# A change to a kernel

A Trainium2 kernel in raw Bass. Each change is traced through the code before it is run; then its result is given, and at the end why.

## The inputs

From the reference program:

~~~python
D_MODEL = 1024
BATCH = 1
SEQ = 1024
DEPTH = 2
CTX_LEN = 256
GRID_W = 64
Q_BLOCK = 128
ROPE_BASE = 10000.0
EPS = 1e-6
GQA_HEADS = 8
GQA_KV_HEADS = 2
GQA_HEAD_DIM = 64
MLA_HEADS = 8
MLA_Q_RANK = 256
MLA_KV_RANK = 128
MLA_NOPE_DIM = 64
MLA_ROPE_DIM = 32
MLA_V_DIM = 64
ATTN_WIDTH = GQA_HEADS * GQA_HEAD_DIM + MLA_HEADS * MLA_V_DIM
ATTN_SPLITS = (GQA_HEADS * GQA_HEAD_DIM, GQA_KV_HEADS * GQA_HEAD_DIM, GQA_KV_HEADS * GQA_HEAD_DIM,
               MLA_Q_RANK, MLA_KV_RANK, MLA_ROPE_DIM, ATTN_WIDTH)
ATTN_IN = (GQA_HEADS + 2 * GQA_KV_HEADS) * GQA_HEAD_DIM + MLA_Q_RANK + MLA_KV_RANK + MLA_ROPE_DIM + ATTN_WIDTH
HY_WIDTH = D_MODEL
HY_ORDER = 2
HY_SHORT = 3
HY_BANDS = 16
HY_EMB = 1 + 2 * HY_BANDS
HY_FFN = 64
HY_FAST_DECAY = 0.3
HY_SLOW_DECAY = 1.5
HY_DECAY_TARGET = 1e-2
CONV_CH = D_MODEL // 2
CONV_WIDTH = 31
SB_HEADS = 8
SB_HEAD_DIM = 64
SB_WIDTH = SB_HEADS * SB_HEAD_DIM
EV_IN = 2 * CONV_CH + 3 * SB_WIDTH
EV_OUT_IN = CONV_CH + SB_WIDTH
def setup_inputs(seed=0):
    out = dict(first_inputs(seed))
    for name, value in second_inputs(seed + 1).items():
        if name != "x":
            out[name + "_2"] = value
    return out
def setup_inputs(seed=0):
    import zlib
    import numpy as np
    out = dict(_drawn_inputs(seed))
    spreads = {}
    factors = {'attn_q_norm': 5.718,
     'attn_k_norm': 7.489,
     'mla_q_norm': 6.615,
     'hy_conv_b': 17.534,
     'hy_freq': 4.135,
     'ev_dw_b_2': 3.386,
     'ev_ln_b_2': 4.556,
     'ev_q_g_2': 3.668,
     'ev_k_g_2': 5.114,
     'od_rg_b_2': 25.375,
     'od_ig_b_2': 8.0,
     'hy_ffn_b2': 3.209}
    for name, (base, spread) in spreads.items():
        noise = np.random.default_rng([zlib.crc32(name.encode()), seed]).standard_normal(out[name].shape)
        drawn = base * np.exp(spread * noise) if base else spread * noise
        out[name] = __import__('jax').numpy.asarray(drawn.astype(out[name].dtype))
    for name, factor in factors.items():
        out[name] = (out[name] * factor).astype(out[name].dtype)
    return out
~~~

## The kernel

This version passes the check below. Parts that the changes do not touch are left out, as marked.

~~~python
from contextlib import ExitStack
import math
import numpy as np
import concourse.bass as bass
from concourse import mybir
F32 = mybir.dt.float32
I32 = mybir.dt.int32
ALU = mybir.AluOpType
ACT = mybir.ActivationFunctionType
AX = mybir.AxisListType
P = 128
D = 1024
# ... lines 13 to 35 left out
def signals(n):
    return n + START
# ... lines 38 to 95 left out
class Projection:
    def __init__(self, nc, ctx):
# ... lines 98 to 103 left out
        self.x_in = [sem(f"x_in{s}") for s in range(2)]
        self.sems = [self.cols_in, self.heads_in, self.ukv_in] + self.kv_in + self.x_in
class Queries:
    def __init__(self, nc, ctx):
# ... lines 108 to 113 left out
        self.x_in = [sem(f"x_in{s}") for s in range(2)]
        self.sems = [self.cols_in, self.uq_in] + self.q_in + self.x_in
KV_CHUNKS = [(C_K, C_CKV), (C_CKV, C_GATE)]
Q_CHUNKS = [(0, QA), (C_GATE, C_GATE + NC), (C_GATE + NC, W_IN)]
def load_projection(sp, d, early):
    for s in range(2):
        sp.dma_start(early.x[:, s, :], d["ctx"][0][s * P:(s + 1) * P, :]).then_inc(early.x_in[s], 16)
# ... lines 121 to 129 left out
def load_queries(sp, d, early):
    load_rows(sp, d, early, 0)
    sp.dma_start(early.col_rows[2 * KT:, :], d["norm_w"][0].rearrange("(kt p) -> kt p", p=P)).then_inc(early.cols_in, 16)
    for s in range(2):
        sp.dma_start(early.x[:, s, :], d["x"][0][s * P:(s + 1) * P, :]).then_inc(early.x_in[s], 16)
# ... lines 135 to 143 left out
    S, Q = 2, MODS_AT_ONCE
# ... lines 145 to 269 left out
def attention_project(nc, tag, d, ident, src, n_tiles, key0, vec, with_queries, early, queries):
    S = 2
# ... lines 272 to 287 left out
    with ExitStack() as ctx:
# ... lines 289 to 312 left out
        cols_in, x_in, heads_in = mine_early.cols_in, mine_early.x_in, early.heads_in
# ... lines 314 to 349 left out
        with nc.Block() as block:
            @block.sync
            def _(sp):
                def load_x(n, s):
                    sp.wait_ge(normed, signals(n * S + (s + 1)))
                    at = bass.ds(n * (S * P) + s * P, P) if not isinstance(n, int) else slice((n * S + s) * P, (n * S + s + 1) * P)
                    sp.dma_start(x[:, s, :], src[at, :]).then_inc(x_in[s], 16)
# ... lines 357 to 426 left out
            def _(act):
                def square(n, s):
                    act.wait_ge(x_in[s], signals(n * 16 + 16))
# ... lines 430 to 949 left out
def three_parts(eng, n_tiles, front, ahead, middle, back, after, prepare=None):
# ... lines 951 to 1004 left out
def project_out(nc, tag, ident, src, gate, w, gain, resid, dst, final_w=None, norm=None, route=None, early=None, ahead=None):
    S = 2
    planes = len(src.shape) == 3
    with ExitStack() as ctx:
# ... lines 1009 to 1039 left out
        a_in, x_in = [sem(f"a_in{s}") for s in range(S)], [sem(f"x_in{s}") for s in range(S)]
# ... lines 1041 to 1046 left out
        with nc.Block() as block:
            @block.sync
            def _(sp):
# ... lines 1050 to 1058 left out
                def load_x(n, s):
                    sp.wait_ge(summed, signals(n * S + (s + 1)))
                    sp.dma_start(x[:, s, :], resid[rows_of(n, s), :]).then_inc(x_in[s], 16)
# ... lines 1062 to 1160 left out
            def _(dve):
# ... lines 1162 to 1172 left out
                def back(n, s):
# ... lines 1174 to 1181 left out
                    dve.wait_ge(x_in[s], signals(n * 16 + 16))
# ... lines 1183 to 2092 left out
        after, barred = sb("after", [P, P]), sb("barred", [P, P])
# ... lines 2094 to 2261 left out
def stage_recurrence(nc, d, ident, hT, gain, resid, dst, norm, route):
# ... lines 2263 to 2265 left out
    with ExitStack() as ctx:
# ... lines 2267 to 2278 left out
        px, py, pr, pi = (pb(n, [P, 2, NC]) for n in ("px", "py", "pr", "pi"))
# ... lines 2280 to 2307 left out
        x_in, stored = [sem(f"x_in{s}") for s in range(2)], [sem(f"stored{s}") for s in range(2)]
# ... lines 2309 to 2324 left out
        with nc.Block() as block:
            @block.sync
            def _(sp):
# ... lines 2328 to 2348 left out
                def load_x(n, s):
                    sp.wait_ge(summed, signals(n * 2 + (s + 1)))
                    sp.dma_start(x[:, s, :], resid[rows_of(n, s), :]).then_inc(x_in[s], 16)
# ... lines 2352 to 2515 left out
            def _(dve):
# ... lines 2517 to 2568 left out
                def add(t):
# ... lines 2570 to 2578 left out
                    dve.wait_ge(x_in[s], signals(16 * (t // 2) + 16))
# ... lines 2580 to 2620 left out
def moe_blocks(nc, d, tag, ident, layer, scores_in, dest, gate, tokens, vecs, owners, changes, w1, w3, w2, w_in, gain, resid,
               resid_rows, resid_in):
    S = 2
    with ExitStack() as ctx:
# ... lines 2625 to 2638 left out
        x_in = [sem(f"x_in{s}", software=True) for s in range(S)]
        token_ready, asked, turned, xT_act, xT_dve = (
            sem(n) for n in ("token_ready", "asked", "turned", "xT_act", "xT_dve"))
# ... lines 2642 to 2645 left out
        LAST = STEPS // S - 1
        def sequence(eng, first, step):
            first()
            with eng.Fori(0, LAST) as i:
                step(i, 1, True)
                step(i + 1, 0, True)
            step(LAST, 1, False)
        def before(n, s):
            return (n, 0) if s else (n - 1, 1)
        def after(n, s):
            return (n + 1, 0) if s else (n, 1)
        assert STEPS % S == 0 and S == 2
        ROUND = 1.5 * 2.0 ** 23
        GE = [P, TT, GROUPS, PER_GROUP]
        ROWS = TT * TOP
        rooms = [xT[:, :, :].rearrange("p k n -> p (k n)"), x[:, 0, :], hid[:, :], hidT[:, :, :].rearrange("p k n -> p (k n)")]
        left = [[0, KT * P], [0, D], [0, FF], [0, FF]]
        def carve(shape):
            n = math.prod(shape[1:])
            for room, at in zip(rooms, left):
                if at[0] + n <= at[1]:
                    flat = room[0:shape[0], at[0]:at[0] + n]
                    at[0] += n
                    if len(shape) == 2:
                        return flat
                    if len(shape) == 3:
                        return flat.rearrange("p (a b) -> p a b", b=shape[2])
                    return flat.rearrange("p (a b c) -> p a b c", b=shape[2], c=shape[3])
        bias, iota, earlier = carve([P, EXPERTS]), carve([P, P]), carve([P, P])
        ones, token_no = carve([P, P]), carve([P, TT])
        scores, biased = scores_in[:, :, :].rearrange("p t (g e) -> p t g e", g=GROUPS), carve(GE)
        hi, lo = carve([P, TT, GROUPS, 2]), carve([P, TT, GROUPS, 2])
        top, second, low2 = (carve([P, TT, GROUPS]) for _ in range(3))
        best, index = carve([P, TT]), carve([P, TT])
        equal, group_hot = carve([P, TT, PER_GROUP]), carve([P, TT, GROUPS])
        prod, inside = carve(GE), carve([P, TT, PER_GROUP])
        local_hot = carve([P, TT, PER_GROUP])
        hot = [carve(GE) for _ in range(TOP)]
        chosen = carve(GE)
        sel, sel_sum = carve([P, TT, TOP]), carve([P, TT])
        base = carve([P, TT + 1, EXPERTS])
        blocks, end, start = (carve([P, EXPERTS]) for _ in range(3))
        place = carve([P, TT, EXPERTS])
        dest_f, row_block, lane, step_no, row_place = (carve([P, ROWS]) for _ in range(5))
        owner, changed = carve([1, PLACES]), carve([1, PLACES])
        in_block = carve([P, ROWS, COLUMNS])
        spare = w2[LANES - 1].rearrange("p kt n -> p (kt n)")
        at_place = spare[:, 0:ROWS * P].rearrange("p (j b) -> p j b", b=P)
        passed = spare[0:1, ROWS * P:ROWS * P + PLACES * EXPERTS].rearrange("p (b e) -> p b e", e=EXPERTS)
        prefix = h1[:, 0:TT * EXPERTS].rearrange("p (t e) -> p t e", e=EXPERTS)
        totals = h3[:, 0:TT * EXPERTS].rearrange("p (t e) -> p t e", e=EXPERTS)
        table = hturn[:, 0, 0:COLUMNS]
        first_in, tables_in, gain_in, consts = sem("first_in"), sem("tables_in"), sem("gain_in"), sem("consts")
        steps, counted, summed, owned, located, tabled = (
            sem(n) for n in ("steps", "counted", "summed", "owned", "located", "tabled"))
        begin([s for lane_in in w_in for s in lane_in] + [resid_in])
        with nc.Block() as block:
            @block.sync
            def _(sp):
                def next_experts(t):
                    at = [bass.ds(t + l * STEPS, 1) for l in range(LANES)]
                    return [(sp.value_load(owners[0:1, a], min_val=0, max_val=EXPERTS - 1),
                             sp.value_load(changes[0:1, a], min_val=0, max_val=1)) for a in at]
                def refill(m, experts):
                    for l, (one, new) in enumerate(experts):
                        load_part(sp, d, layer, (w1, w3, w2)[m][l], m, one, new).then_inc(w_in[l][m], 16)
                def up_weights(t, experts):
                    for m, made in enumerate((h1_made, h3_made)):
                        sp.wait_ge(made, signals(t))
                        refill(m, experts)
                def down_weights(t, experts):
                    sp.wait_ge(y_made, signals(t))
                    refill(2, experts)
                sp.dma_start(bias, row(d["router_b_2"], P)).then_inc(first_in, 16)
                sp.dma_start(iota, d["k_iota"]).then_inc(first_in, 16)
                for dst, k in ((earlier, "k_earlier"), (token_no, "k_token")):
                    sp.dma_start(dst, d[k]).then_inc(tables_in, 16)
                for n, v in enumerate((shift, scale, norm_w)):
                    sp.dma_start(cols[:, n, :], v.rearrange("(p kt) -> p kt", kt=KT)).then_inc(cols_in, 16)
                sp.dma_start(gain_row[:, :], row(gain, P)).then_inc(gain_in, 16)
# ... lines 2726 to 2734 stand in the diff
                with sp.Fori(1, STEPS - 1) as t:
                    up_weights(t + 1, next_experts(t + 1))
                    down_weights(t, next_experts(t))
                down_weights(STEPS - 1, next_experts(STEPS - 1))
                sp.wait_ge(h1_made, signals(STEPS))
                sp.dma_start(resid_rows[:, :, :], resid.rearrange("(t p) c -> p t c", p=P)).then_inc(resid_in, 16)
                for l in range(LANES):
                    for m in range(PARTS):
                        sp.wait_ge(w_in[l][m], signals(16 * STEPS))
            @block.gpsimd
            def _(pool):
                nc.gpsimd.memset(ones, 1.0).then_inc(consts, 1)
                def gather(n, s, first=False):
                    b = n * S + s
                    pool.wait_ge(token_ready, signals(b + 1))
                    if not first:
                        pool.wait_ge(turned, signals(b * 2 - 2))
                        pool.wait_ge(y_out[s], signals(n * 16 - 16))
                    pool.sem_inc(asked, 1)
                    pool.indirect_dma_start(x[:, s, :], None, d["h2"], bass.IndirectOffsetOnAxis(ap=token[:, s:s + 1], axis=0))\
                        .then_inc(x_in[s], 16)
                def first():
                    gather(0, 0, True)
                    gather(0, 1, True)
                def step(n, s, more):
                    if more:
                        gather(*after(n, s))
                sequence(pool, first, step)
            @block.vector
            def _(dve):
                tt, stt, ts = nc.vector.tensor_tensor, nc.vector.scalar_tensor_tensor, nc.vector.tensor_scalar
                reduce = nc.vector.tensor_reduce
                link = Chain(dve, steps).link
                def wide(a, n):
                    return a.unsqueeze(len(a.shape)).to_broadcast(list(a.shape) + [n])
                def first(out_hot, values, n):
                    link(reduce(best[:, :], values, AX.X, ALU.max))
                    link(tt(equal[:, :, :], values, wide(best[:, :], n), ALU.is_equal))
                    numbers = iota[:, 0:n].unsqueeze(1).to_broadcast([P, TT, n])
                    link(stt(equal[:, :, :], equal[:, :, :], -64.0, numbers, ALU.mult, ALU.add))
                    link(reduce(index[:, :], equal[:, :, :], AX.X, ALU.min))
                    link(ts(index[:, :], index[:, :], 64.0, None, ALU.add))
                    link(tt(out_hot, numbers, wide(index[:, :], n), ALU.is_equal))
                dve.wait_ge(first_in, signals(16 * 2))
                link(tt(biased[:, :, :, :].rearrange("p t g e -> p t (g e)"), scores[:, :, :, :].rearrange("p t g e -> p t (g e)"),
                        bias[:, :].unsqueeze(1).to_broadcast([P, TT, EXPERTS]), ALU.add))
                evens, odds = (biased[:, :, :, n::2] for n in range(2))
                link(tt(hi[:, :, :, :], evens, odds, ALU.max))
                link(tt(lo[:, :, :, :], evens, odds, ALU.min))
                link(tt(top[:, :, :], hi[:, :, :, 0], hi[:, :, :, 1], ALU.max))
                link(tt(second[:, :, :], hi[:, :, :, 0], hi[:, :, :, 1], ALU.min))
                link(tt(low2[:, :, :], lo[:, :, :, 0], lo[:, :, :, 1], ALU.max))
                link(tt(second[:, :, :], second[:, :, :], low2[:, :, :], ALU.max))
                link(tt(top[:, :, :], top[:, :, :], second[:, :, :], ALU.add))
                first(group_hot[:, :, :], top[:, :, :], GROUPS)
                link(tt(prod[:, :, :, :], biased[:, :, :, :], wide(group_hot[:, :, :], PER_GROUP), ALU.mult))
                link(reduce(inside[:, :, :], prod[:, :, :, :].rearrange("p t g e -> p t e g"), AX.X, ALU.add))
                for a in range(TOP):
                    first(local_hot[:, :, :], inside[:, :, :], PER_GROUP)
                    link(tt(hot[a][:, :, :, :], local_hot[:, :, :].unsqueeze(2).to_broadcast(GE), wide(group_hot[:, :, :], PER_GROUP),
                            ALU.mult))
                    if a == 0:
                        link(stt(inside[:, :, :], local_hot[:, :, :], -1e30, inside[:, :, :], ALU.mult, ALU.add))
                tt(chosen[:, :, :, :], hot[0][:, :, :, :], hot[1][:, :, :, :], ALU.add).then_inc(counted, 1)
                def pick(out, which, table):
                    link(tt(prod[:, :, :, :], which[:, :, :, :], table, ALU.mult))
                    link(reduce(out, prod[:, :, :, :].rearrange("p t g e -> p t (g e)"), AX.X, ALU.add))
                for a in range(TOP):
                    pick(sel[:, :, a], hot[a], scores[:, :, :, :])
                link(tt(sel_sum[:, :], sel[:, :, 0], sel[:, :, 1], ALU.add))
                link(nc.vector.reciprocal(sel_sum[:, :], sel_sum[:, :]))
                for a in range(TOP):
                    link(tt(gate[:, a, :], sel[:, :, a], sel_sum[:, :], ALU.mult))
                dve.wait_ge(summed, signals(1))
                link(ts(base[:, 0, :], totals[:, 0, :], 0.0, None, ALU.mult))
                for t in range(TT):
                    link(tt(base[:, t + 1, :], base[:, t, :], totals[:, t, :], ALU.add))
                link(ts(blocks[:, :], base[:, TT, :], 1.0 / MB, 0.5 - 0.5 / MB, ALU.mult, ALU.add))
                link(ts(blocks[:, :], blocks[:, :], ROUND, None, ALU.add))
                link(ts(blocks[:, :], blocks[:, :], ROUND, None, ALU.subtract))
# ... lines 2815 to 2851 left out
                def column(n, s):
                    dve.wait_ge(x_in[s], n * 16)
# ... lines 2854 to 2936 left out
            def _(pe):
# ... lines 2938 to 2949 left out
                def rows(n, s):
                    b = n * S + s
                    pe.wait_ge(x_in[s], n * 16 + 16)
# ... lines 2953 to 3005 left out
def load_part(sp, d, layer, dst, m, one, new=None):
# ... lines 3007 to 3009 left out
def moe_combine(nc, d, tag, ident, y, x, x_in, dst, dest, gate, norm=None):
    S = 4
    with ExitStack() as ctx:
# ... lines 3013 to 3034 left out
        with nc.Block() as block:
# ... lines 3036 to 3097 left out
            def _(dve):
                dve.wait_ge(x_in, signals(16))
# ... lines 3100 to 3157 left out
def stage_experts(nc, d, ident, layer, scores, room, src, dst, norm=None):
# ... lines 3159 to 3163 left out
    with ExitStack() as ctx:
# ... lines 3165 to 3170 left out
        x_in = sem("x_in")
        with ExitStack() as inner:
# ... lines 3173 to 3177 left out
            moe_blocks(nc, d, f"blocks{layer}", ident, layer, scores, dest, gate, tokens, ffn_norm(d, layer), owners, changes,
                       w1, w3, w2, w_in, g2, src, w1b, x_in)
        y = w3_all[:, :, :, :].rearrange("p l kt f -> p (l kt f)").rearrange("p (s a c) -> p s a c", a=TOP, c=D)
        moe_combine(nc, d, f"combine{layer}", ident, y, w1b, x_in, dst, dest, gate, norm)
# ... lines 3182 to 3278 left out
~~~

## The check

Each version is built for the chip and then run in the instruction-level simulator with its race detector on. The run must end, and the outputs must be finite and agree with the reference within bounds. A version can fail by a data race, a semaphore race, a deadlock, NaN or inf, wrong values, a read of memory that it has not written, or a refusal by the build. The simulator fills memory that was never written with NaN and refuses most reads of bytes that still belong to an earlier tile.

## Change 1, to the kernel above

~~~diff
--- before.py
+++ after.py
@@ -2726,9 +2726,6 @@
                 sp.wait_ge(owned, signals(1))
                 each = [sp.value_load(owners[0:1, l * STEPS:l * STEPS + 1], min_val=0, max_val=EXPERTS - 1) for l in range(LANES)]
                 for m, dst in enumerate((w1, w3, w2)):
-                    if m == 1:
-                        for s in range(S):
-                            sp.wait_ge(x_in[s], 16)
                     for l in range(LANES):
                         load_part(sp, d, layer, dst[l], m, each[l]).then_inc(w_in[l][m], 16)
                 up_weights(1, next_experts(1))
~~~

### Trace

1. There is one hunk, in the sync block of `moe_blocks`. It removes `if m == 1: for s in range(S): sp.wait_ge(x_in[s], 16)`, two waits ahead of the first load of `w3`. The loop over `(w1, w3, w2)` keeps its shapes, indices and increments of `w_in[l][m]`. The buffers concerned are `w3`, `w2`, and whatever else lives in them. The semaphores are `x_in[0]` and `x_in[1]`.

2. Who raises `x_in`? `gather(0, 0, True)` and `gather(0, 1, True)` on the Pool queue each do `.then_inc(x_in[s], 16)`. The semaphore is made with `software=True`, and the remaining waits use `n * 16` and `n * 16 + 16` without `signals`, so 16 means that the first gather has landed. Waits clear nothing, so removing two leaves every value unchanged. The waits of `rows` and `column` remain. No semaphore race comes from this.

3. Can the run hang? Removing a wait on sync adds no dependency. `up_weights(1, ...)` still waits for `signals(1)` of `h1_made` and `h3_made`, and the first loads still give each `w_in[l][m]` its first 16. Over `STEPS` rounds each reaches 16 * STEPS as before. No cycle appears.

4. What did the waits imply beyond the data of `x`? Gather 0 is preceded by `pool.wait_ge(token_ready, signals(1))`, and gather 1 by `signals(2)`. Each reads `token[:, s:s + 1]` as its offsets. So `x_in[s] >= 16` also meant that the first two token columns had been worked out, hence that the routing work behind them was over.

5. Does that routing work use the weight buffers? `spare = w2[LANES - 1].rearrange(...)` says so. `at_place = spare[:, 0:ROWS * P]` takes the first ROWS * 128 columns of the last `w2` lane on all partitions, and `passed = spare[0:1, ROWS * P:...]` follows on partition 0. The carved rooms are `xT`, `x[:, 0, :]`, `hid` and `hidT`; `prefix` and `totals` sit in `h1` and `h3`, `table` in `hturn`. None of those names `w1` or `w3`.

6. Trace the new first trips. Sync waits for `owned` at `signals(1)`, loads the owner registers, then issues m = 0 into `w1[l]`, m = 1 into `w3[l]`, m = 2 into `w2[l]`. At m = 0 and m = 1 no printed alias is struck. At m = 2, l = LANES - 1, the DMA writes `w2[LANES - 1]`, the bytes of `at_place` and `passed`. Before the change it came after both gathers; now only `owned` stands ahead.

7. Does `owned` cover those bytes? The owner row that sync reads comes from counting over `passed`, so `passed` plausibly is finished by then. `at_place`, of shape [P, ROWS, P], is by its name and shape the one-hot of each row's place, which belongs with `in_block` in building `table` and then `token`. The semaphores are declared as `owned, located, tabled`, which puts location and table after ownership. The lines that write and read `at_place` and raise `owned` are left out, so their order cannot be quoted.

8. Could another wait close it? `h1_made` and `h3_made` are waited on only after the initial loads. The `w_in` increments order readers after the load, not the load after earlier users. The single sync queue issues in order, but the earlier weight loads take no part in the routing work. The Trainium skill's overview states that engines are independent processors synchronised only by semaphores, so elapsed time gives no order between this DMA and VectorE or TensorE accesses.

9. Is the wait only for bandwidth, giving the gathers the DMA engines first? Its place at m == 1, earlier than `w2` needs, fits that aim too. Yet it is the only printed wait between `owned` and the write of `spare`. For the removal to be harmless, `owned` would have to come after the last read of `at_place`; then waiting early on `owned` would gain little.

10. The first fault to expect is an unordered overlap between the initial `w2[LANES - 1]` load and the writes or reads of `at_place`. Damaged offsets or weights would follow only if timing let them collide; the race is reported first. The remaining doubt is the unprinted place of the `owned` increment. The forecast is a data race.

Verdict before the run: it fails with a data race (chance of passing: 12 in 100).

### Result

The version failed with a data race.

~~~text
RaceCondition: Single-core race (core 0)
WRITE(moe0_w2) without proper synchronization with prior op WRITE(moe0_w2) which is DVE instruction #2295, but this WRITE is only synchronized with DVE instructions through #2276. The current op is SDMA packets on HWDGE queue of SP (qSPDynamicHW) engines 0,1,2,3,4,5,6,7,8,9,10,11,12,13,14,15 (#480 on engine 0).
Prior Instruction I-16066 : DVE TensorTensor wait:S[blocks0_steps]>=76 out=[dt.float32@moe0_w2_set+12288:[[16384, 128], [1, 2048]]] in=[dt.float32@blocks0_x_set+800:[[2048, 128], [1, 16], [0, 128]], dt.float32@blocks0_xT_set+16:[[1024, 128], [0, 16], [1, 128]]] op=AluOpType.is_equal  update:S[blocks0_located]++1
Current Instruction I-15288 :  SP DMACopy out=[dt.float32@moe0_w2_set+12288:[[16384, 128], [1, 4096]], R64[SP_bcreg0_lo:SP_bcreg0_hi]] in=[dt.float32@in_ex_w2_2_set:R[SP_tmp_15278][[4096, 128], [1, 4096]], R64[SP_bcreg0_lo:SP_bcreg0_hi]] queue=qSPDynamicHW mode=Copy oob_is_err=True cce_op=AluOpType.bypass single_packet=False ant_dge_precooked=True  update:S[moe0_w_in32]+=16
~~~

## Trying a fix

Steps 6, 7 and 10 found this fault. The prior write is `at_place`, 2048 columns from 12288, DVE #2295, raising `blocks0_located`; the SP load writes 4096 from 12288, ordered only through #2276. The `w2` loads need both `x_in` waits; `w3` does not.

~~~diff
--- before.py
+++ after.py
@@ -2727,4 +2727,7 @@
                 each = [sp.value_load(owners[0:1, l * STEPS:l * STEPS + 1], min_val=0, max_val=EXPERTS - 1) for l in range(LANES)]
                 for m, dst in enumerate((w1, w3, w2)):
+                    if m == 2:
+                        for s in range(S):
+                            sp.wait_ge(x_in[s], 16)
                     for l in range(LANES):
                         load_part(sp, d, layer, dst[l], m, each[l]).then_inc(w_in[l][m], 16)
~~~

Both first gathers must land before any `w2` load, as in the passing version, so the routing work in `spare` is over. The `w3` loads stay ahead of the waits. The first gathers need no weights, so no cycle forms, and a later gather's increment follows the counted one through `turned`. The remaining risk is a left-out use of the `w3` bytes during routing that the first race hid; no printed alias shows one. Chance of passing: 90 in 100.

The patched version passed the check.

The run confirms that the `x_in` waits close the race and that no second fault showed; nothing ran on a chip. The patch cures it but orders more than needed. "The `w2` loads need both `x_in` waits" is false: only `w2[LANES - 1]` holds `spare`, and gather 1 already waits `signals(2)` of `token_ready`, so the wait on `x_in[1]` also covers what gather 0 waited for. It gives up overlap of the other `w2` lanes with routing and gathers. The lines that raise `token_ready` and `turned` are left out, so the code shown does not prove that routing in `spare` is over by then, or that a later gather's increment follows the counted one; the pass agrees with both.

## Why change 1 failed

The deciding rule is in the Trainium skill's overview, and the message shows it broken: different engines synchronize only through semaphores. Before the change the removed `x_in[s]` waits kept the load of `w2[LANES - 1]` behind the use of `at_place`, because each first gather passes `pool.wait_ge(token_ready, signals(b + 1))`. The lines that raise `token_ready` are left out, but the two runs bear this out: without the waits the write of `at_place` is unordered against the load, and with them ahead of the `w2` loads no race is reported. On a chip the race could spoil token offsets or the expert's weights; that is not run.

The trace in hindsight. Steps 5 to 7 decided it. The message settles what steps 7 and 10 left open: `owned` does not reach the write of `at_place`. Step 7 inferred that order from names and the declaration `owned, located, tabled`; its remark that `passed` is finished by `owned` is not settled by the message. The patched version's pass agrees with step 6: the `w3` loads ran ahead of the waits with no race reported.

To carry over. When a wait ahead of a load is removed, look up every alias of the destination (here `spare` on the last `w2` lane) and check that every scratch access is still ordered before the load, even where the removed semaphore is named for another buffer.
